# A change to a kernel

A Trainium2 kernel in raw Bass. Each change is traced through the code before it is run; then its result is given, and at the end why.

## The inputs

From the reference program:

~~~python
D_MODEL = 1024
BATCH = 1
SEQ = 256
DEPTH = 2
CHUNK = 64
N_MIXERS = 2
N_LAYERS_A = (DEPTH + N_MIXERS - 1) // N_MIXERS
N_LAYERS_B = DEPTH // N_MIXERS
CONV_A_WIDTH = 31
CONV_B_WIDTH = 3
N_GROUPS = 4
EXPERTS_PER_GROUP = 8
N_EXPERTS = N_GROUPS * EXPERTS_PER_GROUP
TOP_K = 2
D_EXPERT = D_MODEL // 2
ROUTE_BLOCK = 128
ALPHA = (2.0 * DEPTH) ** 0.25
BETA = (8.0 * DEPTH) ** -0.25
LN_EPS = 1e-5
HEAD_DIM = 64
ROPE_THETA = 10000.0
A_HEADS = 8
A_CONFIGS = ((128, 1), (512, 4), (2048, 16))
B_HEADS = 8
B_KV_HEADS = 2
B_WINDOW = 128
C_HEADS = 8
IDX_HEADS = 8
IDX_DIM = 64
TOPK_MAX = 256
QUERY_BLOCK = 128
BAND_BLOCK = 128
D_FF = 2816
DN_ALPHA = (2 * DEPTH) ** 0.25
DN_BETA = (8 * DEPTH) ** -0.25
A_W = A_HEADS * HEAD_DIM
B_QW = B_HEADS * HEAD_DIM
B_KW = B_KV_HEADS * HEAD_DIM
C_W = C_HEADS * HEAD_DIM
D_IN = sum(IN_SIZES)
_drawn_inputs = setup_inputs
def setup_inputs(seed=0):
    out = dict(first_inputs(seed))
    for name, value in second_inputs(seed + 1).items():
        if name != "x":
            out[name + "_2"] = value
    return out
def setup_inputs(seed=0):
    import zlib
    import numpy as np
    out = dict(_drawn_inputs(seed))
    spreads = {}
    factors = {'a_b_in': 6.142,
     'a_b_dw': 4.054,
     'a_ln_g': 15.743,
     'a_ln_b': 15.8,
     'a_b_out': 8.837,
     'r_b_group': 11.284,
     'r_b_expert': 7.376,
     'sink_b_2': 23.839,
     'mix_ln_b': 2.694,
     'ffn_ln_g': 2.783,
     'ffn_ln_b': 2.968}
    for name, (base, spread) in spreads.items():
        noise = np.random.default_rng([zlib.crc32(name.encode()), seed]).standard_normal(out[name].shape)
        drawn = base * np.exp(spread * noise) if base else spread * noise
        out[name] = __import__('jax').numpy.asarray(drawn.astype(out[name].dtype))
    for name, factor in factors.items():
        out[name] = (out[name] * factor).astype(out[name].dtype)
    return out
~~~

## The kernel

This version passes the check below. Parts that the changes do not touch are left out, as marked.

~~~python
from collections import namedtuple
from contextlib import ExitStack
import numpy as np
import concourse.bass as bass
from concourse import mybir
F32 = mybir.dt.float32
F32R = mybir.dt.float32r
U32 = mybir.dt.uint32
I32 = mybir.dt.int32
ALU = mybir.AluOpType
ACT = mybir.ActivationFunctionType
AX = mybir.AxisListType.X
P = 128
T = 256
D = 1024
KC = 8
# ... lines 17 to 20 left out
ALPHA = (2.0 * DEPTH) ** 0.25
# ... lines 22 to 25 left out
SLOT = 2048
NSLOT = 8
# ... lines 28 to 35 left out
SPAN = 256
# ... lines 37 to 42 stand in the diff
NVAL = 200
# ... lines 44 to 122 left out
    def mark(self, name, *label, by=1):
        if name not in self.sems:
            self.sems[name] = self.make(name)
        assert self.owner.setdefault(name, self.now) == self.now, (name, label)
        self.count[name] = self.count.get(name, 0) + by
        if self.blank:
            self.value[name, label] = self.count[name]
        assert self.value[name, label] >= self.count[name], (name, label)
        return self.sems[name], by
    def at(self, name, *label):
        if self.blank and (name, label) not in self.value:
            return None, 1
        assert self.value[name, label] > 0
        return self.sems[name], self.value[name, label]
# ... lines 137 to 149 left out
def hybrid_steps():
    out, ropes = [], []
    def raw():
        out.extend(("raw", name) for _, name in ropes if ("raw", name) not in out)
    def turn():
# ... lines 155 to 165 stand in the diff
    for f in range(2):
        proj("feat", ("k", f))
    first = [("feat", ("qi", f)) for f in range(4)] + [("vals",)] + [("feat", ("qc", f)) for f in range(4)]
    for n, step in enumerate(first):
# ... lines 170 to 183 left out
    def heads(br, fill):
# ... lines 185 to 189 left out
        def scores(j):
            turn()
            if j % 2 == 0:
                out.append(("scores", br, j // 2))
        if br == "c":
            scores(0)
# ... lines 196 to 207 stand in the diff
            if j < 3:
                scores(j + 1)
                if len(fill) > 1 and j < (1 if br == "a" else 2):
# ... lines 211 to 217 stand in the diff
                filler()
            if (br, j) == ("c", 3):
# ... lines 220 to 227 stand in the diff
                while fill:
# ... lines 229 to 241 left out
    for step in gates[7:] + branch("a"):
        proj(*step)
    return out
def program(nc, I, out):
    with ExitStack() as ctx:
        def sb(name, shape, dt=F32):
            return ctx.enter_context(nc.sbuf_tensor(name, shape, dt))
        sig = Signals(lambda name: ctx.enter_context(nc.semaphore(name)))
        mark, at = sig.mark, sig.at
        const = sb("const", [P, NCONST])
        ident = const[:, C_ID:C_ID + P]
        tri = const[:, C_TRI:C_TRI + P]
        i5 = const[:, C_I5:C_I5 + 512]
        ones = sb("ones", [P, P])
        ring = sb("ring", [P, NSLOT, SLOT])
        xa = sb("xa", [P, 2, D])
        vv = sb("vv", [P, 2, D])
# ... lines 259 to 277 left out
        small = sb("small", [P, 512])
# ... lines 279 to 289 left out
        YB = [ctx.enter_context(nc.psum_tensor(f"y{i}", [P, 512], F32)) for i in range(4)]
        WB = [ctx.enter_context(nc.psum_tensor(f"w{i}", [P, 512], F32)) for i in range(4)]
# ... lines 292 to 294 left out
        ca = small[:, 8:16]
# ... lines 296 to 321 left out
        cact = area(10496, KC, 32)
# ... lines 323 to 331 left out
        vh = zsp[:, :, :, :].rearrange("p a b t -> p (a b t)").rearrange("p (t d) -> p t d", t=2)
        vl = wsp[:, 0:2, 1, :]
# ... lines 334 to 338 left out
        oh_ = area(224, 2, 2, 32)
# ... lines 340 to 344 left out
        jk = area(504, 4, 32)
        oo = area(632, 2, 32)
        xg = area(768, 2, KC, SPAN)
        row_b = area(4864, D)
        Sg = wsp[:, 0:2, 0, 0:2 * SPAN].rearrange("p u (t n) -> p u t n", t=2)
# ... lines 350 to 371 left out
        va, vals = take(2, 512), take(2, NVAL)
# ... lines 373 to 375 left out
        raw, rot = take(2, T), take(2, T)
        gates = [take(KC, T), take(KC, T)]
        sm = take(4, 384)
        isc = take(384)
# ... lines 380 to 385 stand in the diff
        def col(name, i):
# ... lines 387 to 394 left out
        pieces, units, first = [], [], {}
# ... lines 396 to 411 left out
        def want_ada(l, cb, kc):
            wanted.append(("ada", l, cb, kc))
# ... lines 414 to 465 left out
        for kc in range(KC):
# ... lines 467 to 473 left out
        for kc in range(KC):
# ... lines 475 to 478 left out
        for kc in range(KC):
# ... lines 480 to 482 left out
        for f in range(KC):
            j, q = divmod(f, 2)
# ... lines 485 to 493 stand in the diff
        want_experts(1)
# ... lines 495 to 498 left out
        piece_of, unit_list = {}, [w for w in wanted if w[0] == "unit"]
# ... lines 500 to 515 left out
        for w in wanted:
# ... lines 517 to 521 left out
            elif w[0] == "ada":
# ... lines 523 to 529 stand in the diff
                src = I[("e_w_gate", "e_w_up")[u]][l, e_, 512 * g:512 * g + 512, :]
                piece_of[w] = len(pieces)
                assert len(pieces) % 2 == u
                pieces.append({"parts": [(lambda r: r, src.rearrange("(p k) n -> p (k n)", p=P))], "units": [],
# ... lines 534 to 581 left out
        later = ["ffn0"] + norms[norms.index("ffn1"):]
        h_bias = {"ffn0": ab_b[:, 1, :], "ffn1": colr("ffn_ln_b", 8, 8)}
        for l in range(DEPTH):
# ... lines 585 to 593 stand in the diff
# ... lines 594 to 635 left out
        def down_read(l, e_):
            return at("ring_read", "once", l, e_) if e_ in ONCE else at("ring_read", piece_of["down", l, e_, 1])
        def up_read(l, e_):
            return at("ring_read", piece_of["up", l, e_, 3])
        def gathers_at(e_):
            g = e_ // GROUP + 1
            return [(g, e_ % GROUP)] if g < E // GROUP else []
        def by_four(a):
            return a.rearrange("p (g q k) -> p g k q", g=2, k=4)
        def in_chunks(a):
            return a.rearrange("p (g k q) -> p g k q", g=2, k=4)
        def by_two(a):
            return a.rearrange("p (q c) -> p q c", c=2)
        def sync_engine(sp):
# ... lines 650 to 696 left out
            for n, piece in enumerate(pieces):
# ... lines 698 to 714 left out
                if n == FIRST_ADA:
                    sp.dma_start(xa[:, :, :], I["x"][0].rearrange("(t p) d -> p t d", p=P)).then_inc(*mark("in_x", 0, by=16))
                if n >= NSLOT:
# ... lines 718 to 723 stand in the diff
                    sp.dma_start(view(ring[:, n % NSLOT, :]), src).then_inc(*mark(f"ring{n % NSLOT}", n, by=16))
                for l in range(DEPTH):
                    if n == piece_of["down", l, E - 1, 1] and not sig.blank:
# ... lines 727 to 733 left out
        def tensor_engine(pe):
            def ada(l, cb, kc):
                n = piece_of["ada", l, cb, kc]
                if kc == 0:
                    if (l, cb) == (0, 0):
# ... lines 739 to 747 stand in the diff
                for g in range(4):
# ... lines 749 to 754 stand in the diff
                    pe.wait_ge(*at("ada_col", 0, 0))
                elif (l, cb) == (1, 0):
                    pe.wait_ge(*at("a_u", KC - 1))
# ... lines 758 to 764 stand in the diff
            def spread(l, which, banks):
                pe.wait_ge(*at("ada_col", l, 1 + which))
# ... lines 767 to 800 left out
            def router(l, n):
# ... lines 802 to 813 left out
                for t in range(2):
                    o = YB[1 + t][:, 0:40]
                    for kc in range(KC):
                        if kc % 4 == 0:
# ... lines 818 to 823 stand in the diff
            def first_two_x(i):
                def product(u, w, h, start=False):
                    for kc in range(KC):
                        if u == 0 and w == 0 and kc % 2 == 0:
                            pe.wait_ge(*(hi_done if h is hh else lo_done)(kc // 2))
                        ins = pe.matmul(a_pair(0)[u], halves(i + u)[w][:, kc * P:(kc + 1) * P], h[:, kc, :], start=start and kc == 0,
                                        stop=h is hl and kc == KC - 1)
                    return ins
# ... lines 832 to 848 left out
            def keep_busy(bank, times):
                for _ in range(times):
                    pe.matmul(bank[:, 0:T], ident, vecs[:, 0:T], start=True, stop=True)
# ... lines 852 to 944 left out
            def out_rows(key, between=lambda k: None):
                i0 = first[key]
                kept = HELD if i0 + 3 in held else 0
                for k in range(KC - 3):
                    pe.wait_ge(*low_done(i0 + k))
                    pe.wait_ge(*at("z_hi", key, k))
                    pe.wait_ge(*at("z_lo", key, k))
                    (first_tokens if i0 + k in held else row)(k, KC, i0 + k, *z_tiles(key, k))
                    between(k)
                last_rows(key, KC, lambda k: i0 + k, lambda k: z_tiles(key, k), kept)
# ... lines 955 to 1022 left out
            def mixer_b():
                i0 = first["b"]
                for f in range(KC):
# ... lines 1026 to 1034 left out
                    b = WB[2 * f % 4 + 1]
# ... lines 1036 to 1061 stand in the diff
                pe.matmul(w[:, 0:32], tri, oo[:, 1, :], start=False, stop=True).then_inc(*mark("route_pe", "ranks", l, 1))
                pe.wait_ge(*at("route_v", l, "rk1", 0))
# ... lines 1064 to 1073 stand in the diff
                    i = banks[0] % 4
                    banks[0] += 1
                    if i in freed:
                        pe.wait_ge(*at(*freed[i]))
                    freed[i] = (name, *label)
                    return WB[i]
                def gather(g, q):
# ... lines 1081 to 1098 stand in the diff
                    for h in range(2):
                        if e_ % GROUP == 0:
                            pe.wait_ge(*at("xg_s", l, g, 2 * h))
                            pe.wait_ge(*at("xg_v", l, g, 2 * h + 1))
# ... lines 1103 to 1133 left out
                def turn(e_):
                    i = e_ % 2
                    b = bank("he", l, e_)
                    pe.wait_ge(*at("hd", l, e_))
                    for c in range(2):
                        ins = pe.transpose(b[:, c * P:(c + 1) * P], hd[:, i, c * P:(c + 1) * P], ident)
                    ins.then_inc(*mark("hd_turned", l, e_))
                    if e_ % 2 == 0:
                        g, u, x0 = e_ // GROUP, (e_ // GROUP) % 2, CAP * (e_ % GROUP)
                        b = bank("ct", l, e_ // 2)
                        if e_ % GROUP == 0:
                            pe.wait_ge(*at("weighed", l, g, 1, 2))
                            pe.wait_ge(*at("same", 0))
                        for t in range(2):
                            pe.matmul(b[:, t * P:(t + 1) * P], Sg[:, u, t, x0:x0 + P], same[:, :], start=True, stop=True)
                        for t in range(2):
                            ins = pe.matmul(b[:, T:T + P], ones[:, :], Cg[:, u, t, x0:x0 + P], start=t == 0, stop=t == 1)
                        ins.then_inc(*mark("ct_turned", l, e_ // 2))
# ... lines 1152 to 1188 left out
                def spread_scale(h):
                    b = bank("row_made", h)
                    pe.wait_ge(*at("fold_b", 0))
                    for q in range(4):
# ... lines 1193 to 1203 stand in the diff
                    if l == 0 and e_ == 1:
                        ada_turn(1, 1)
# ... lines 1206 to 1481 left out
        def vector_engine(ve):
            def ada_col(l, cb):
                ve.wait_ge(*at("ada_turned", l, cb))
                src = ada_cols(l, cb)[:, :].rearrange("p (j g r) -> p j g r", j=4, g=4)[:, :, :, 0]
                dst = mcol[:, l, cb * 16:(cb + 1) * 16].rearrange("p (g j) -> p j g", g=4)
                ve.tensor_tensor(dst, src, colr("ada_b", 48 * l + 16 * cb, 16).rearrange("p (g j) -> p j g", g=4), ALU.add).then_inc(
                    *mark("ada_col", l, cb))
# ... lines 1489 to 1529 left out
                def low(u):
                    ve.wait_ge(*hi_done(u))
                    ve.tensor_tensor(hl[:, 2 * u:2 * u + 2, :], ht[:, u, :, :], hh[:, 2 * u:2 * u + 2, :].bitcast(F32),
                                     ALU.subtract).then_inc(*mark("h_lo_v", u))
# ... lines 1534 to 1542 left out
            def norm(n, gate):
# ... lines 1544 to 1546 left out
                def half(t, h):
# ... lines 1548 to 1550 left out
                    if (t, h) == (0, 0):
                        if nx >= 0:
                            ve.wait_ge(*x_done(norms[nx]))
                        else:
# ... lines 1555 to 1560 stand in the diff
                        ve.wait_ge(*at("w_used", last_unit(key)))
# ... lines 1562 to 1712 left out
            def rotary_tables():
# ... lines 1714 to 1732 left out
# ... lines 1733 to 1739 stand in the diff
                    ve.tensor_tensor(uB[:, f, 2:2 + T], WB[2 * f % 4][:, T:2 * T] if f else YB[1][:, 0:T], tmpB[:, f % 4, :],
                                     ALU.mult).then_inc(*mark("b_u", f))
                    if f in (1, 2):
                        for h in range(2):
# ... lines 1744 to 1751 stand in the diff
                    ve.tensor_scalar(zB[:, f, :], uB[:, f, 0:T], col("b_w_dw", f), None, ALU.mult).then_inc(*mark("b_conv", f, 0))
                    for i in (1, 2):
                        ve.wait_ge(*at("b_conv", f, i - 1))
# ... lines 1755 to 1766 stand in the diff
# ... lines 1767 to 1808 left out
                def both(t):
                    ve.wait_ge(*at("route_v", l, "oh0", t))
                    ve.wait_ge(*at("route_v", l, "oh1", t))
                    ve.scalar_tensor_tensor(oo[:, t, :], oh_[:, t, 0, :], 1.0, oh_[:, t, 1, :], ALU.mult, ALU.add).then_inc(
                        *mark("route_v", l, "oo", t))
                def negative(t, j):
                    ve.wait_ge(*at("route_v", l, ("gmax", "emax")[j], t))
                    ve.tensor_scalar(neg[:, t, j:j + 1], m8[:, t, j, 0:1], -1.0, None, ALU.mult).then_inc(*mark("route_v", l, f"neg{j}", t))
                def rank(t, j):
                    ve.wait_ge(*at("route_pe", "ranks", l, t))
                    b, i = (YB[3], WB[1])[t], 2 * t + j
                    ve.tensor_tensor_reduce(jk[:, i, :], oh_[:, t, j, :], b[:, 0:32], 1.0, 0.0, ALU.mult, ALU.add,
                                            rk[:, i:i + 1]).then_inc(*mark("route_v", l, f"rk{j}", t))
                def slots(t):
                    two = slice(2 * t, 2 * t + 2)
# ... lines 1824 to 1832 left out
                def choose(g, t):
                    u = g % 2
                    if g >= 2 and t == 0:
                        ve.wait_ge(*at("gathered", l, g - 2, 3))
                        ve.wait_ge(*at("ct_turned", l, 2 * (g - 2) + 1))
                    ve.wait_ge(*(at("route_v", l, "sg0", t) if g == 0 else at("route_v", l, f"sg{g}")))
                    ve.tensor_scalar(Sg[:, u, t, :], i5[:, 0:SPAN], sg[:, g, 2 * t:2 * t + 1], None, ALU.is_equal).then_inc(
# ... lines 1840 to 1846 stand in the diff
                    for name, after, make in (
                            ("w1", "e2", lambda t: ve.tensor_scalar(sc[:, t, 4:5], sc[:, t, 3:4], 1.0, None, ALU.add)),
# ... lines 1849 to 1894 left out
                choose(0, 0)
                for j in range(2):
# ... lines 1897 to 1907 stand in the diff
# ... lines 1908 to 1941 left out
                def gathered(g, q):
                    u = g % 2
                    ve.wait_ge(*at("gathered", l, g, q))
                    if g == 0:
                        ve.wait_ge(*at("route_s", "scale", l))
                    if g >= 2 and q == 1:
                        ve.wait_ge(*at("ring_read", piece_of["up", l, GROUP * (g - 2) + GROUP - 1, 3]))
                    for k in range(2):
                        kc = 2 * q + k
                        ve.tensor_scalar(xg[:, u, kc, :], bank_of(("gather", g, q))[:, SPAN * k:SPAN * k + SPAN],
                                         ab[:, 2, kc:kc + 1], ab[:, 3, kc:kc + 1], ALU.mult, ALU.add).then_inc(*mark("xg_v", l, g, q))
                order = moe_banks(l)
# ... lines 1954 to 1963 stand in the diff
                        i = e_ % 2
                        ve.wait_ge(*at("silu", l, e_))
                        b = bank_of(("up", e_))
# ... lines 1967 to 2102 left out
            def hybrid(key, l, n):
# ... lines 2104 to 2110 left out
                for s in steps:
# ... lines 2112 to 2185 left out
                    elif s[0] == "branch":
# ... lines 2187 to 2191 left out
                        for c in range(2):
# ... lines 2193 to 2200 left out
                            else:
# ... lines 2202 to 2209 stand in the diff
# ... lines 2210 to 2215 left out
                        ve.tensor_tensor(ol[:, j, :], bo[:, 0:256], oh[:, j, :].bitcast(F32), ALU.subtract).then_inc(
# ... lines 2217 to 2219 left out
# ... lines 2220 to 2226 stand in the diff
                    if c == 0:
# ... lines 2228 to 2237 left out
                if br == "b":
                    sk = sink[:, l, 2 * j:2 * j + 2, :].rearrange("p h t -> p (h t)")
                    ve.tensor_tensor(mx, mx, sk, ALU.max).then_inc(*mark("soft_v", key, br, j, "sink"))
                    ve.wait_ge(*at("soft_v", key, br, j, "sink"))
                ve.tensor_scalar(nmx, mx, -1.0, None, ALU.mult).then_inc(*mark("soft_v", key, br, j, "neg"))
                if br == "b":
# ... lines 2244 to 2249 stand in the diff
                    ve.wait_ge(*at("soft_v", key, br, j, "den"))
# ... lines 2251 to 2261 left out
            ve.tensor_copy(cact, ca.unsqueeze(2).to_broadcast([P, KC, 32])).then_inc(*mark("act_c", 0))
# ... lines 2263 to 2310 left out
        def scalar_engine(ac):
# ... lines 2312 to 2328 left out
            def to_feature_later(n):
                for t in range(2):
                    for f in range(KC):
                        ac.wait_ge(*at("n_turned", n, t, bank_end(n, t, f)))
                        ac.activation(hh[:, f, t * P:(t + 1) * P], turned_at(n, t, f), ACT.Identity, bias=h_bias[n][:, f:f + 1]).then_inc(
                            *mark("h_hi", n, t, f))
            def z_high(key, k, dst, src, *ready):
# ... lines 2336 to 2342 stand in the diff
            def mixer_a():
# ... lines 2344 to 2395 left out
                for f in range(KC):
# ... lines 2397 to 2400 left out
                    if f >= 2:
# ... lines 2402 to 2413 stand in the diff
                    ac.wait_ge(*at("w_used", i0 + 3 * f + 1))
                    ac.copy(tmpB[:, f % 4, :], (WB[2 * f % 4] if f else YB[0])[:, 0:T]).then_inc(*mark("b_raw", f))
# ... lines 2416 to 2419 left out
                        z_high("b_out", f - 1, z_tiles("b_out", f - 1)[0], zB[:, f - 1, :], "b_z", f - 1)
# ... lines 2421 to 2424 left out
            def moe(l, n):
                order = moe_banks(l)
                def bank_of(what):
                    return WB[order.index(what) % 4][:, :]
                def gathered(g, q):
                    u = g % 2
                    ac.wait_ge(*at("gathered", l, g, q))
                    if g == 0:
                        ac.wait_ge(*at("route_s", "scale", l))
                    if g >= 2 and q == 0:
                        ac.wait_ge(*at("ring_read", piece_of["up", l, GROUP * (g - 2) + GROUP - 1, 3]))
                    for k in range(2):
                        kc = 2 * q + k
                        ac.activation(xg[:, u, kc, :], bank_of(("gather", g, q))[:, SPAN * k:SPAN * k + SPAN], ACT.Identity,
                                      bias=ab[:, 3, kc:kc + 1], scale=ab[:, 2, kc:kc + 1]).then_inc(*mark("xg_s", l, g, q))
                def norm_row(name, v, h):
                    if (v, h) == (0, 0):
                        ac.wait_ge(*(down_read(l, 3) if name[0:3] == "mix" else x_done(f"mix{l}")))
                    ac.wait_ge(*at("scale_rows", name, v, h))
                    ac.activation(lnp[:, v, h * 512:(h + 1) * 512], bank_of((name, v, h)), ACT.Copy,
                                  scale=1.0 if name == "ffn1" else ALPHA).then_inc(*mark("ln_scaled", name, v, h))
# ... lines 2446 to 2543 left out
            def hybrid(key, l):
# ... lines 2545 to 2551 left out
                for s in steps:
# ... lines 2553 to 2592 left out
                    elif s[0] == "index":
                        ac.wait_ge(*at("idx_dots", key, s[1]))
                        for h in range(4 * s[1], 4 * s[1] + 4):
                            if h >= 2:
                                ac.wait_ge(*at("idx_sum", key, h - 2))
# ... lines 2598 to 2604 stand in the diff
                        ac.wait_ge(*at("soft_v", key, br, j, "neg"))
# ... lines 2606 to 2661 left out
        def pool_engine(po):
# ... lines 2663 to 2679 left out
            def mixer_a():
# ... lines 2681 to 2694 left out
# ... lines 2695 to 2714 stand in the diff
# ... lines 2715 to 2734 left out
            def hybrid(key, l):
# ... lines 2736 to 2738 left out
                for s in steps:
                    if s[0] == "raw":
# ... lines 2741 to 2744 left out
# ... lines 2745 to 2751 stand in the diff
# ... lines 2752 to 2781 left out
                hi, lo = z_tiles("b_out", f)
# ... lines 2783 to 2793 left out
        late_pe, late_ve, late_ac, late_dma, late_in, late_step = [
            ctx.enter_context(nc.semaphore("late_" + name)) for name in ("pe", "ve", "ac", "dma", "in", "step")]
# ... lines 2796 to 2799 left out
        for name, run in (("sp", sync_engine), ("pe", tensor_engine), ("ve", vector_engine), ("ac", scalar_engine), ("po", pool_engine)):
# ... lines 2801 to 2849 left out
~~~

## The check

Each version is built for the chip and then run in the instruction-level simulator with its race detector on. The run must end, and the outputs must be finite and agree with the reference within bounds. A version can fail by a data race, a semaphore race, a deadlock, NaN or inf, wrong values, a read of memory that it has not written, or a refusal by the build. The simulator fills memory that was never written with NaN and refuses most reads of bytes that still belong to an earlier tile.

## Change 1, to the kernel above

~~~diff
--- before.py
+++ after.py
@@ -37,6 +37,7 @@
 SEG = ((0, 128), (128, 384))
 ADA_ORDER = ((0, 1), (0, 2))
 ADA_AT = (0, 2, 4, 6, 8, 10, 12, 14, 16)
+ADA_V = (0, 0, 1, 2, 3, 5, 6, 7, 8)
 C_ID, C_INV, C_SAME, C_MA, C_MB, C_MC, C_IO, C_IG, C_TRI, C_I5 = 0, 128, 129, 161, 545, 929, 1313, 1345, 1377, 1505
 NFIRST = 161
 NCONST = 2017
@@ -155,11 +156,20 @@
         raw()
         out.extend(ropes)
         ropes.clear()
+    open_ = []
+    def divide():
+        out.extend(open_)
+        open_.clear()
+    def front(br, j):
+        out.append(("front", br, j))
+    def exps(br, j):
+        out.append(("exps", br, j))
+        open_.append(("divide", br, j))
     def proj(*step):
         out.append(step)
-        if step == ("va", 0):
-            raw()
-        else:
+        raw()
+        divide()
+        if step != ("va", 0):
             turn()
         if step[0] == "feat":
             ropes.append(("rope", step[1]))
@@ -196,12 +206,13 @@
         turn()
         proj(*fill.pop(0))
         raw()
-        out.append(("softmax", br, 0))
+        front(br, 0)
+        exps(br, 0)
         for j in range(4):
             if (br, j) == ("c", 0):
+                front(br, 1)
                 proj(*fill.pop(0))
-                raw()
-                out.append(("softmax", br, 1))
+                exps(br, 1)
                 points[0] -= 1
             elif (br, j) != ("a", 2):
                 filler()
@@ -211,7 +222,8 @@
                     proj(*fill.pop(0))
                     raw()
                 if (br, j) not in (("c", 0), ("b", 2)):
-                    out.append(("softmax", br, j + 1))
+                    front(br, j + 1)
+                    exps(br, j + 1)
             if (br, j) == ("a", 3):
                 proj("gate", 0, 6)
             else:
@@ -220,8 +232,11 @@
                 out.append(("scores", "b", 0, 0))
             out.append(("turned", br, j))
             if (br, j) == ("b", 2):
-                out.append(("softmax", br, 3))
-            turn()
+                front(br, 3)
+                exps(br, 3)
+                raw()
+            else:
+                turn()
             if br != "a" and j == 3:
                 out.append(("scores", "b", 0, 1) if br == "c" else ("scores", "a", 0))
             elif (br, j) == ("a", 2):
@@ -380,6 +395,7 @@
         pt = take(2, 384)
         maskc = take(384)
         stt = take(2, 2, 4)
+        ada_acc = vv[:, :, :].rearrange("p t d -> p (t d)")
         mT = vv[:, :, :].rearrange("p a (b t) -> p (a b) t", t=T)
         oh = zsp[:, :, 0, :]
         ol = zsp[:, :, 1, :]
@@ -485,9 +501,8 @@
             want_cols("b_in", I["b_w_in"][0], D + 256 * j, q)
             want_cols("b_in", I["b_w_in"][0], 2 * D + 256 * j, q)
             want_cols("b_in", I["b_w_in"][0], 256 * j, q)
-            if 1 <= f < 5:
-                for kc in range(2 * f - 2, 2 * f):
-                    want_ada(1, 2, kc)
+            for kc in range(ADA_V[f], ADA_V[f + 1]):
+                want_ada(1, 2, kc)
         want_stage("b_out")
         for k in range(KC):
             want_row("b_out", I["b_w_out"][0], k)
@@ -523,7 +538,7 @@
                 _, l, cb, kc = w
                 piece_of[w] = len(pieces)
                 pieces.append({"parts": [(lambda r: r, I["ada_w"][l, kc * P:(kc + 1) * P, cb * 2048:(cb + 1) * 2048])],
-                               "units": []})
+                               "units": [], "by_v": (l, cb) == (1, 2)})
             elif w[0] == "up":
                 _, l, e_, h = w
                 g, u = divmod(h, 2)
@@ -585,9 +600,9 @@
             for j in range(3):
                 h_bias[f"n{l}{j}"] = colr("ln_b_2", 8 * (3 * l + j), 8)
         def ada_sum(l, cb):
-            return YB[2] if (l, cb) == (0, 2) else YB[0]
+            return {(0, 2): YB[2], (1, 2): WB[1]}.get((l, cb), YB[0])
         def ada_cols(l, cb):
-            return {(0, 2): YB[3], (1, 0): WB[1]}.get((l, cb), YB[1])
+            return {(0, 2): YB[3], (1, 0): WB[1], (1, 2): WB[0]}.get((l, cb), YB[1])
         def shift_last(copy, r, g):
             f = KC - 1
             return copy(u4[32 * r:32 * r + 32, (f - CONV_V) % SHIFTED, g, :], uA[32 * g:32 * g + 32, f, r:r + UW])
@@ -718,6 +733,8 @@
                     if pieces[n - NSLOT]["units"]:
                         for i in pieces[n - NSLOT]["units"]:
                             sp.wait_ge(*low_done(i))
+                    elif pieces[n - NSLOT].get("by_v"):
+                        sp.wait_ge(*at("ada_added", n - NSLOT))
                     else:
                         sp.wait_ge(*at("ring_read", pieces[n - NSLOT].get("read", n - NSLOT)))
                 for view, src in piece["parts"]:
@@ -739,9 +756,6 @@
                         pe.wait_ge(*at("act_c", 0))
                     elif (l, cb) == (1, 1):
                         pe.wait_ge(*at("norm_v", "mix0", "gated", 0, 1))
-                    elif (l, cb) == (1, 2):
-                        pe.wait_ge(*at("act_c", 1))
-                        pe.wait_ge(*at("b_raw", 0))
                     elif (l, cb) != (0, 2):
                         pe.wait_ge(*at("ada_row", *{(0, 1): (0, 0), (1, 0): (0, 1)}[l, cb]))
                 pe.wait_ge(*at(f"ring{n % NSLOT}", n))
@@ -749,6 +763,12 @@
                     ins = pe.matmul(ada_sum(l, cb)[32 * g:32 * g + 32, :], cact[:, kc, :], ring[:, n % NSLOT, g * 512:(g + 1) * 512],
                                     start=kc == 0, stop=kc == KC - 1)
                 ins.then_inc(*mark("ring_read", n))
+            def ada_total():
+                pe.wait_ge(*at("ada_added", piece_of["ada", 1, 2, KC - 1]))
+                pe.wait_ge(*at("b_gate", 6))
+                for g in range(4):
+                    ins = pe.matmul(ada_sum(1, 2)[32 * g:32 * g + 32, :], ones[:, 0:32], ada_acc[:, g * 512:(g + 1) * 512], start=True, stop=True)
+                ins.then_inc(*mark("ring_read", "ada_v"))
             def ada_turn(l, cb):
                 pe.wait_ge(*at("ada_row", l, cb))
                 if (l, cb) == (0, 1):
@@ -758,7 +778,7 @@
                 elif (l, cb) == (1, 1):
                     pe.wait_ge(*at("route_v", 0, "fixed", 0))
                 elif (l, cb) == (1, 2):
-                    pe.wait_ge(*at("b_u", 0))
+                    pe.wait_ge(*at("b_u", 6))
                 for j in range(4):
                     ins = pe.transpose(ada_cols(l, cb)[:, j * P:(j + 1) * P], mrow[:, j * P:(j + 1) * P], ident)
                 ins.then_inc(*mark("ada_turned", l, cb))
@@ -818,6 +838,9 @@
                             pe.wait_ge(*at("route_s", "n_t", l, t, kc // 4))
                         ins = pe.matmul(o, n_t[:, t, kc, :], wr_n[:, kc, :], start=kc == 0, stop=kc == KC - 1)
                     ins.then_inc(*mark("route_pe", "logits", l, t))
+                if l == 0:
+                    for kc in range(2):
+                        ada(1, 1, kc)
                 pe.wait_ge(*at("route_v", l, "oo", 0))
                 pe.matmul(YB[3][:, 0:32], tri, oo[:, 0, :], start=True, stop=True).then_inc(*mark("route_pe", "ranks", l, 0))
                 router_scale(l)
@@ -1036,26 +1059,25 @@
                     if f >= 2:
                         pe.wait_ge(*at("b_gate", f - 2))
                     proj(b[:, 0:T], i0 + 3 * f + 2)
-                    if 1 <= f < 5:
-                        for kc in range(2 * f - 2, 2 * f):
-                            ada(1, 2, kc)
-                    if f == 6:
-                        ada_turn(1, 2)
                     if f == 3:
                         pe.wait_ge(*at("x_part", 1, 1))
                         spread(1, 0, YB[2:4])
                 pe.wait_ge(*at("gate_wide", 1, 0, 1))
-                pe.wait_ge(*at("ada_col", 1, 2))
-                out_rows("b_out")
+                def between(k):
+                    if k == 2:
+                        ada_total()
+                    elif k == 4:
+                        ada_turn(1, 2)
+                out_rows("b_out", between)
             def moe(l, n):
                 key = ("moe", l)
                 router(l, n)
                 b = YB[3]
                 if l == 0:
-                    for kc in range(2):
+                    for kc in range(2, 5):
                         ada(1, 1, kc)
                 else:
-                    keep_busy(WB[0], 3)
+                    keep_busy(WB[0], 1)
                 pe.wait_ge(*at("route_v", l, "oo", 1))
                 w = WB[1]
                 pe.matmul(w[:, 0:32], ones[:, :], oo[:, 0, :], start=True, stop=False)
@@ -1064,10 +1086,8 @@
                 pe.matmul(b[:, 64:96], ones[:, :], oo[:, 0, :], start=True, stop=False)
                 pe.matmul(b[:, 64:96], ones[:, :], oo[:, 1, :], start=False, stop=True).then_inc(*mark("route_pe", "counts", l))
                 if l == 0:
-                    for kc in range(2, 4):
+                    for kc in range(5, KC):
                         ada(1, 1, kc)
-                else:
-                    keep_busy(WB[0], 4)
                 banks = [0]
                 freed = {}
                 def bank(name, *label):
@@ -1081,18 +1101,33 @@
                     u = g % 2
                     b = bank("xg_v" if q % 2 else "xg_s", l, g, q)
                     if q == 0:
-                        pe.wait_ge(*at("chosen", l, g))
-                    if g == 0 and q == 3:
-                        pe.wait_ge(*at("route_s", "scale", l))
+                        pe.wait_ge(*at("chosen", l, g, "whole", 1))
                     for k in range(2):
                         kc = 2 * q + k
                         for t in range(2):
                             for j, a in enumerate((vh, vl)):
-                                if g == 0 and kc % 4 == 0:
-                                    pe.wait_ge(*(at("route_s", "v_hi", l, t, kc // 4) if j == 0 else at("v_lo", l, t, kc // 4)))
                                 ins = pe.matmul(b[:, SPAN * k:SPAN * k + SPAN], a[:, t, kc * P:(kc + 1) * P], Sg[:, u, t, :],
                                                 start=t == 0 and j == 0, stop=t == 1 and j == 1)
                     ins.then_inc(*mark("gathered", l, g, q))
+                def gather_first():
+                    dsts = [bank("xg_v" if q % 2 else "xg_s", l, 0, q) for q in range(4)]
+                    for t in range(2):
+                        pe.wait_ge(*at("chosen", l, 0, "whole", t))
+                        for kc in range(KC):
+                            if kc % 4 == 0:
+                                pe.wait_ge(*at("route_s", "v_hi", l, t, kc // 4))
+                            if kc == 6:
+                                pe.wait_ge(*at("route_s", "scale", l))
+                            o = dsts[kc // 2][:, SPAN * (kc % 2):SPAN * (kc % 2) + SPAN]
+                            pe.matmul(o, vh[:, t, kc * P:(kc + 1) * P], Sg[:, 0, t, :], start=t == 0 and kc % 2 == 0, stop=False)
+                    for kc in range(KC):
+                        for t in range(2):
+                            if kc % 4 == 0:
+                                pe.wait_ge(*at("v_lo", l, t, kc // 4))
+                            o = dsts[kc // 2][:, SPAN * (kc % 2):SPAN * (kc % 2) + SPAN]
+                            ins = pe.matmul(o, vl[:, t, kc * P:(kc + 1) * P], Sg[:, 0, t, :], start=False, stop=t == 1)
+                        if kc % 2:
+                            ins.then_inc(*mark("gathered", l, 0, kc // 2))
                 def up(e_):
                     g, u, x0 = e_ // GROUP, (e_ // GROUP) % 2, CAP * (e_ % GROUP)
                     b = bank("hd", l, e_)
@@ -1193,11 +1228,7 @@
                         c = 4 * h + q
                         ins = pe.matmul(b[:, q * P:(q + 1) * P], ab_b[:, 0, c:c + 1].to_broadcast([P, P]), ident, start=True, stop=True)
                     ins.then_inc(*mark("scale_rows", h))
-                for q in range(4):
-                    gather(0, q)
-                if l == 0:
-                    for kc in range(4, KC):
-                        ada(1, 1, kc)
+                gather_first()
                 for e_ in range(E + 3):
                     if e_ < E:
                         up(e_)
@@ -1555,6 +1586,8 @@
                             ve.wait_ge(*at("bias_v", 2))
                         if gate is None:
                             ve.wait_ge(*at("gate_wide", int(n[3]), 0, 1))
+                        if n == "mix1":
+                            ve.wait_ge(*at("ring_read", "ada_v"))
                     if (t, h) != (1, 1):
                         ve.wait_ge(*at("y_part", key, t, h))
                     else:
@@ -1733,7 +1766,16 @@
                 ve.tensor_scalar(cos[:, :], cos[:, :], -2.0, 1.0, ALU.mult, ALU.add).then_inc(*mark("angle", 10))
             def mixer_b():
                 i0 = first["b"]
-                ve.tensor_copy(cact, ca.unsqueeze(2).to_broadcast([P, KC, 32])).then_inc(*mark("act_c", 1))
+                def add_ada(kc):
+                    n = piece_of["ada", 1, 2, kc]
+                    ve.wait_ge(*at(f"ring{n % NSLOT}", n))
+                    if kc == 0:
+                        ve.wait_ge(*at("n_turned", "ffn0", 1, KC - 1))
+                        ve.tensor_scalar(ada_acc, ring[:, n % NSLOT, :], ca[:, 0:1], None, ALU.mult).then_inc(*mark("ada_added", n))
+                    else:
+                        ve.wait_ge(*at("ada_added", piece_of["ada", 1, 2, kc - 1]))
+                        ve.scalar_tensor_tensor(ada_acc, ring[:, n % NSLOT, :], ca[:, kc:kc + 1], ada_acc, ALU.mult, ALU.add).then_inc(
+                            *mark("ada_added", n))
                 for f in range(KC):
                     weight_lows(ve, i0 + 3 * f + 5)
                     ve.wait_ge(*at("b_raw", f))
@@ -1744,8 +1786,6 @@
                             new_x("ffn0", f - 1, h)
                     if f == 4:
                         spread(1, 0, None)
-                    if f == KC - 1:
-                        ada_col(1, 2)
                     ve.wait_ge(*at("b_u", f))
                     if f == 0:
                         ve.wait_ge(*at("b_pad", 0))
@@ -1755,12 +1795,15 @@
                         ve.scalar_tensor_tensor(zB[:, f, :], uB[:, f, i:i + T], col("b_w_dw", i * 8 + f), zB[:, f, :], ALU.mult,
                                                 ALU.add).then_inc(*mark("b_conv", f, i))
                     weight_lows(ve, i0 + min(3 * f + 6, 3 * KC + 2))
+                    for kc in range(ADA_V[f], ADA_V[f + 1]):
+                        add_ada(kc)
                     ve.wait_ge(*at("b_conv", f, 2))
                     ve.wait_ge(*at("b_gate", f))
                     ve.tensor_tensor(zB[:, f, :], zB[:, f, :], gbB[:, f, :], ALU.mult).then_inc(*mark("b_z", f))
                 for k in range(KC):
                     weight_lows(ve, first["b_out"] + min(k + AHEAD + 1, KC))
-                    if k == 3:
+                    if k == 6:
+                        ada_col(1, 2)
                         fold_mix(1)
             def moe(l, n):
                 def v(label, make):
@@ -1840,7 +1883,11 @@
                         *mark("chosen", l, g, t))
                     ve.wait_ge(*at("chosen", l, g, t))
                     ve.scalar_tensor_tensor(Sg[:, u, t, :], i5[:, 0:SPAN], sg[:, g, 2 * t + 1:2 * t + 2], Sg[:, u, t, :].bitcast(F32),
-                                            ALU.is_equal, ALU.add).then_inc(*mark("chosen", l, g))
+                                            ALU.is_equal, ALU.add).then_inc(*mark("chosen", l, g, "whole", t))
+                def row_low(t, h):
+                    ve.wait_ge(*at("route_s", "v_hi", l, t, h))
+                    ve.tensor_tensor(in_chunks(vl[:, t, :])[:, h, :, :], by_four(vv[:, t, :])[:, h, :, :],
+                                     in_chunks(vh[:, t, :].bitcast(F32))[:, h, :, :], ALU.subtract).then_inc(*mark("v_lo", l, t, h))
                 def slots_of(g):
                     v((f"sg{g}",), lambda: ve.tensor_scalar(sg[:, g, :], sg[:, 0, :], -float(SPAN) * g, None, ALU.add))
                 def token_weights():
@@ -1897,11 +1944,11 @@
                     rank(1, j)
                 slots(1)
                 choose(0, 1)
+                for h in range(2):
+                    for t in range(2):
+                        row_low(t, h)
                 done[0] = done[1] = "sg0"
                 prior[0] = ("sg0", 1)
-                slots_of(1)
-                for t in range(2):
-                    choose(1, t)
                 ve.wait_ge(*at("route_pe", "counts", l))
                 v(("cnt",), lambda: ve.tensor_copy(cnt[:, :], YB[3][:, 64:96]))
                 if l == 0:
@@ -1954,10 +2001,13 @@
                 def bank_of(what):
                     return WB[order.index(what) % 4][:, :]
                 gathered(0, 1)
+                slots_of(1)
+                gathered(0, 3)
                 token_weights()
-                gathered(0, 3)
                 weigh(0, 0)
                 weigh(0, 1)
+                for t in range(2):
+                    choose(1, t)
                 other_slots()
                 for e_ in range(E + 3):
                     if e_ < E:
@@ -2202,8 +2252,10 @@
                                 ve.scalar_tensor_tensor(g, g, 1.0, bb, ALU.add, ALU.mult).then_inc(*mark("merged_v", key, br, f))
                     elif s[0] == "scores":
                         lows(3)
-                    elif s[0] == "softmax":
+                    elif s[0] == "front":
                         softmax(key, l, s[1], s[2])
+                    elif s[0] == "divide":
+                        softmax_end(key, s[1], s[2])
                     elif s[0] == "finish":
                         _, br, j = s
                         bo = WB[3]
@@ -2220,7 +2272,7 @@
             def softmax(key, l, br, j):
                 u = j % 2
                 mask = {"c": maskc, "b": const[:, C_MB:C_MB + 384], "a": const[:, C_MA:C_MA + 384]}[br]
-                mx, dn = stt[:, u, 0, :], stt[:, u, 1, :]
+                mx = stt[:, u, 0, :]
                 c = "cba".index(br) * 4 + j
                 for q in range(2):
                     ve.wait_ge(*at("scores", key, br, j // 2))
@@ -2244,6 +2296,11 @@
                     t4 = small[:, 176 + 4 * u:180 + 4 * u]
                     ve.wait_ge(*at("soft_v", key, br, j, "neg"))
                     ve.tensor_tensor(t4, nmx, sk, ALU.add).then_inc(*mark("soft_v", key, br, j, "t4"))
+            def softmax_end(key, br, j):
+                u = j % 2
+                dn = stt[:, u, 1, :]
+                if br == "b":
+                    t4 = small[:, 176 + 4 * u:180 + 4 * u]
                     ve.wait_ge(*at("soft_sink", key, br, j))
                     ve.wait_ge(*at("soft_e", key, br, j))
                     ve.tensor_tensor(dn, dn, t4, ALU.add).then_inc(*mark("soft_v", key, br, j, "den"))
@@ -2336,7 +2393,7 @@
                 ac.wait_ge(*at(*ready))
                 ac.copy(dst, src).then_inc(*mark("z_hi", key, k))
             def ada_row(l, cb):
-                ac.wait_ge(*at("ring_read", piece_of["ada", l, cb, KC - 1]))
+                ac.wait_ge(*(at("ring_read", "ada_v") if (l, cb) == (1, 2) else at("ring_read", piece_of["ada", l, cb, KC - 1])))
                 if (l, cb) != (0, 0):
                     ac.wait_ge(*at("ada_turned", *((l, cb - 1) if cb else (0, 2))))
                 ac.copy(mrow, ada_sum(l, cb)[:, :]).then_inc(*mark("ada_row", l, cb))
@@ -2402,12 +2459,12 @@
                         weight_highs(ac, first["a_out"] + f + 1)
             def weight_out(key):
                 for k in range(KC):
+                    if key == "b_out" and k == 3:
+                        ada_row(1, 2)
                     weight_highs(ac, first[key] + min(k + AHEAD + 1, KC))
             def mixer_b():
                 i0 = first["b"]
                 for f in range(KC):
-                    if f == 5:
-                        ada_row(1, 2)
                     weight_highs(ac, i0 + 3 * f + 4)
                     if f >= 4:
                         ac.wait_ge(*at("b_u", f - 4))
@@ -2598,7 +2655,7 @@
                             ac.activation(sm[:, h % 2, :], YB[h % 4][:, 0:384], ACT.Relu).then_inc(*mark("idx_relu", key, h))
                     elif s[0] == "scores":
                         highs(3)
-                    elif s[0] == "softmax":
+                    elif s[0] == "exps":
                         _, br, j = s
                         u = j % 2
                         nmx, dn = small[:, 160 + 4 * u:164 + 4 * u], stt[:, u, 1, :]
@@ -2695,20 +2752,15 @@
                 po.tensor_tensor(rsd, var, nhalf.to_broadcast([P, 2]), ALU.pow).then_inc(*mark("a_rsd", 0))
                 for f in range(KC):
                     z_low("a_out", f, hl[:, f, :], sqA[:, f, :], hh[:, f, :])
-            def row_lows(l, n):
+            def row_factors(l, n):
                 for t in range(2):
                     po.wait_ge(*at("rstd", n, t))
                     po.tensor_scalar(nm[:, t:t + 1], mv[:, t, 0:1], rs[:, t:t + 1], -1.0, ALU.mult, ALU.mult).then_inc(*mark("shifted", n, t))
                     if t == 0:
                         norm_part(n, 1)
-                for t in range(2):
-                    for h in range(2):
-                        po.wait_ge(*at("route_s", "v_hi", l, t, h))
-                        po.tensor_tensor(in_chunks(vl[:, t, :])[:, h, :, :], by_four(vv[:, t, :])[:, h, :, :],
-                                         in_chunks(vh[:, t, :].bitcast(F32))[:, h, :, :], ALU.subtract).then_inc(*mark("v_lo", l, t, h))
             def moe(l, n):
                 norm_part(n, 0)
-                row_lows(l, n)
+                row_factors(l, n)
                 po.wait_ge(*at("he", l, 12))
                 po.wait_ge(*down_read(l, 9))
                 new_x("mix0" if l == 0 else "mix1")
@@ -2745,7 +2797,7 @@
                         if r >= 2:
                             po.wait_ge(*at("roped", key, ropes[r - r % 2 - 1]))
                         po.tensor_tensor(rot[:, r % 2, :], raw[:, r % 2, :], cos[:, :], ALU.mult).then_inc(*mark("roped_cos", key, s[1]))
-                    elif s[0] == "softmax":
+                    elif s[0] == "divide":
                         _, br, j = s
                         u = j % 2
                         rd = small[:, 192 + 4 * u:196 + 4 * u]
~~~

### Trace

1. The hunks, in order.
- ADA_V is added.
- `hybrid_steps` splits softmax into front, exps and divide.
- `ada_acc` becomes a view of `vv`.
- `want_ada(1,2,kc)` is re-paced, and its pieces get `by_v`.
- `ada_sum(1,2)` moves to WB[1] and `ada_cols(1,2)` to WB[0].
- SP waits `ada_added` for those slots.
- TensorE drops two waits of `ada(1,2)`, gains `ada_total`, and `ada_turn(1,2)` waits `b_u` 6.
- The router takes `ada(1,1,0..1)`; moe takes 2..4 and 5..7; `keep_busy` shrinks.
- `out_rows` gets `between`.
- `gather(0,q)` becomes `gather_first` over WB[0..3].
- The `mix1` norm waits `ring_read "ada_v"`.
- VectorE gains `add_ada` and `row_low`, moves `ada_col(1,2)`, and gets `"whole", t` labels and a new order of `slots_of(1)` and `choose(1,t)`.
- ScalarE moves `ada_row(1,2)`.
- Pool loses the `v_lo` writes and normalises under "divide".

2. ADA_V pacing. Ranges `ADA_V[f]..ADA_V[f+1]` are: f=0 none, f=1 kc 0, f=2 kc 1, f=3 kc 2, f=4 kc 3 and 4, f=5 kc 5, f=6 kc 6, f=7 kc 7. All eight pieces occur once, in the piece list and in VectorE alike. Each `add_ada` waits its ring semaphore and the previous sum. The slot is released by `ada_added` of that same piece. The label is marked for each of the eight, so this closes.

3. Is `vv` free while it is `ada_acc`? kc 0 waits `n_turned ffn0 1 7`, the last transpose of the normalised rows. The next visible writer, the norm of `mix1`, now waits `ring_read "ada_v"`, incremented after the four matmuls that read `ada_acc`. `ca` is `small[:, 8:16]`, which the removed `act_c` 1 copy also read at this point. Closed for the printed users.

4. WB[1] for `ada_total`: the last use in `mixer_b` with f=6 is WB[12%4+1]=WB[1], and f=7 uses WB[2] and WB[3]. `pe.wait_ge(*at("b_gate", 6))` covers the gate's read of WB[1]. WB[0] holds f=6's first pair; the `b_u` 6 wait covers VectorE's read, and `b_u` 6 itself follows `b_raw` 6. Out shapes are 32 x 512 at partitions 32g, one bank each. The sum over 128 partitions through `ones[:, 0:32]` replaces the eight accumulating matmuls and is the same quantity in fp32.

5. Can the b_out chain lock? `out_rows` runs `between` for k=0..4. At k=2 TensorE waits `ada_added` of kc 7 and `b_gate` 6, both issued in VectorE and other work before b_out. ScalarE stops at its k=3 in `ada_row(1,2)` until `ada_v`, having already issued highs beyond row 2. At k=4 TensorE needs `ada_row`, which needs the k=2 step and `ada_turned` (1, 1), marked in the first moe. VectorE reaches `ada_col` at k=6, after issuing lows past row 4. No cycle is formed.

6. The softmax split. For c: front 0, exps 0, front 1, `proj` (which emits divide 0), exps 1. The u=0 and u=1 halves of `stt` stay apart. For b after j=2: front 3, exps 3, then `raw` without divide; the `proj` of the following filler emits divide 3 before `turned`. That filler's body is left out, so the b end is not fully visible. `t4` is recomputed as a view in `softmax_end`, and `dn` is defined there too, so no name is missing.

7. `ada(1,1,0..1)` inside the router writes YB[0]. The logits above wait every `n_t` half, so the turned banks have been read by then. The `cact` bytes are no longer rewritten late, and nothing printed reads them after `ada(1,1)`.

8. `row_low` on VectorE waits `v_hi`, then subtracts two SBUF inputs, both legal. `v_lo` now has one owner, as Pool's marks are deleted. `choose(1,t)` after `weigh` still precedes TensorE's `gather(1,·)` wait on `"whole", 1`, the last mark of the group.

9. Accumulation flags in `gather_first`. Each bank holds two kc of 256 columns. `start=t == 0 and kc % 2 == 0` clears the bank's bits once; the odd kc finds its bits clear and overwrites, as the Trainium skill's PSUM page describes for two groups with disjoint columns in one bank. Later passes accumulate. The four open groups lie in four different banks. The flags are sound.

10. Bank freedom in `gather_first`. `banks = [0]` and `freed` is empty, so `dsts` is WB[0], WB[1], WB[2], WB[3] with no freed wait. Question: who still reads these banks? `w = WB[1]` received the `ranks` of t=1, and VectorE's `rank(1, j)` reads `(YB[3], WB[1])[t]`, that is `WB[1][:, 0:32]`.

The removed wait was `at("chosen", l, g)`. That label was marked for t=0 and again for t=1, so its value was the later count. VectorE's order is `choose(0, 0)`, then `for j in range(2): rank(1, j)`, then `slots(1)`, then `choose(0, 1)`. The old wait therefore came after both reads of WB[1].

11. The new order by hand, l=0. TensorE issues ranks 1, waits `rk1` of t=0 only, issues counts and `ada(1,1,5..7)`, then waits `at("chosen", l, 0, "whole", 0)`. That is the second `chosen` increment, from `choose(0, 0)`, before `rank(1, 0)` in VectorE's queue. It then waits `v_hi` (l, 0, 0), a ScalarE mark, and issues kc 0 and 1 into WB[0].

kc=2 issues `start=True` into `WB[1][:, 0:256]`, with no further wait. `route_s scale` comes only at kc=6, and `"whole", 1` only at t=1.

So `rank(1, 0)` and `rank(1, 1)` may still be reading `WB[1][:, 0:32]` as TensorE overwrites it. The columns overlap and the bank and quadrants are the same. For l=1 there are not even the ada matmuls between.

12. Could `v_hi` close it indirectly? ScalarE's `v_hi` lines are left out. It rounds `vv` into `vh`, which depends on the norm rows and not on ranks; no printed line makes ScalarE wait `rk1` of t=1. The `ranks` wait orders VectorE's read after TensorE's earlier write, not before its later one. Nothing printed orders the pair.

13. Weighing. The ada move, the softmax split and `row_low` close on the printed lines, apart from the omitted filler. The one open fault is the shortened wait on `chosen`, which lets the first gather reach WB[1] before the rank of the second token tile is read. The forecast is a data race between a TensorE write and a VectorE read of WB[1], with finite wrong ranks as a later consequence. The remaining doubt is a left-out ScalarE wait.

Verdict before the run: it fails with a data race (chance of passing: 13 in 100).

### Result

The version failed with a data race.

~~~text
PsumBankConflict: PSUM bank conflict (core 0): PE WRITE(w1) and the earlier DVE READ(w1) both use PSUM bank 5, partitions 0-31, and nothing orders them: the earlier instruction is DVE instruction #227 and engine PE is only synchronized with DVE instructions through #224.
Prior Instruction I-17423 : DVE TENSOR_TENSOR_REDUCE wait:S[route_pe]>=11 out=[dt.float32@arena_set+600:[[13312, 128], [1, 32]], dt.float32@arena_set+483:[[13312, 128], [1, 1]]] in=[dt.float32@arena_set+320:[[13312, 128], [1, 32]], dt.float32@w1_set:[[512, 128], [1, 32]], 0, 1] isa_opcode=174 verify=True op_name=TENSOR_TENSOR_REDUCE rd1_en=True subdim=0 shape=CustomDveShape.TTSS imm2=0.0 row=1 perf_max=0 stateful=False 
Current Instruction I-2923 :  PE Matmult out=[dt.float32@w1_set:[[512, 128], [1, 256]]] in=[dt.float32r@wsp_set:[[6144, 128], [1, 256]], dt.float32r@zsp_set+256:[[2048, 128], [1, 128]]] start_tensor_calc=True stop_tensor_calc=False tile_size=(128, 128) tile_position=(0, 0) 
~~~

## Trying a fix

Steps 10 and 11 found it. `out` at `arena+600` is `jk` row 3 (504 + 3*32), so DVE #227 is `rank(1, 1)` reading `w1`. The PE matmul reads `zsp+256`, which is `vh` at `kc` 2. PE is synchronized only through DVE #224. A repair must wait for `rk1` of token tile 1 before that write.

~~~diff
--- before.py
+++ after.py
@@ -1117,4 +1117,6 @@
                             if kc % 4 == 0:
                                 pe.wait_ge(*at("route_s", "v_hi", l, t, kc // 4))
+                            if (t, kc) == (0, 2):
+                                pe.wait_ge(*at("route_v", l, "rk1", 1))
                             if kc == 6:
                                 pe.wait_ge(*at("route_s", "scale", l))
~~~

The label `rk1`, 1 is marked by `rank(1, 1)`, the last printed read of WB[1] before the gather, so both rank reads precede the write. That rank needs only `ranks` of tile 1, which TensorE issued earlier, so no cycle forms. The remaining risk lies in left-out code: readers of WB[2] or WB[3] that the old wait covered, and a late reader of `vv` such as `new_x` beside `add_ada`. Chance of passing: 72 in 100.

The patched version stopped with an error in the simulator.

~~~text
RuntimeError: I-2948: start=False matmul into w0 outside an open accumulation group in that PSUM bank (none started, already stopped, or the data belongs to another group): missing start=True?
~~~

### A second try, on top of the first

The first fault is gone: the rank race no longer shows, and a second fault that it hid does. In `gather_first` both `kc` of a bank share one group, opened by the single `start=True` on the even `kc` of `t` 0. The low pass sets `stop=t == 1` for each `kc`. So `kc` 0, `t` 1 stops the group of `w0`, and `kc` 1, `t` 0 follows with `start=False`. Counting each wait as one instruction from I-2923 (`kc` 2 in the first run), that matmul is I-2948. The low pass in change 1 brings this in, and every bank has the slip. A second `start=True` would clear the bank's written-bits and lose the high sums, so the stop must come only at `t` 1 of the odd `kc`.

~~~diff
--- before.py
+++ after.py
@@ -1128,5 +1128,5 @@
                                 pe.wait_ge(*at("v_lo", l, t, kc // 4))
                             o = dsts[kc // 2][:, SPAN * (kc % 2):SPAN * (kc % 2) + SPAN]
-                            ins = pe.matmul(o, vl[:, t, kc * P:(kc + 1) * P], Sg[:, 0, t, :], start=False, stop=t == 1)
+                            ins = pe.matmul(o, vl[:, t, kc * P:(kc + 1) * P], Sg[:, 0, t, :], start=False, stop=t == 1 and kc % 2 == 1)
                         if kc % 2:
                             ins.then_inc(*mark("gathered", l, 0, kc // 2))
~~~

Each of the four banks now has one start, on its first matmul, and one stop, on the matmul that marks `gathered`, before any reader. The chip's sums do not depend on the stop flag. The simulator accepted the `start=False` of `kc` 1 in the high pass, so one group may span both column halves. What remains is left-out code, such as a late read of `vv` by `new_x` or the pacing of the softmax steps. Chance of passing: 77 in 100.

The patched version passed the check.

The run confirms that the patched version passes the check; it was not run on a chip. The new wait cures the race and holds back only the matmuls from `kc` 2 on. "A repair must wait for `rk1` of token tile 1" is too strong: a wait on a later VectorE mark, such as that of `choose(0, 1)`, would also order the pair. The second edit changes only the stop flag, so on trn2 the sums stay as they were and that edit only quiets the check. "the stop must come only at `t` 1 of the odd `kc`" is too strong: finishing one half's group before starting the other would also do. Neither edit was tested alone in a passing run.

## Why change 1 failed

The rule that decides the race is that two engines on one bank and quadrant need an order between them; it is in the message and in the Trainium skill's PSUM page. Before the change the later `chosen` mark, from `choose(0, 1)`, put both rank reads ahead of every gather. By that page a real overlap raises an error and mostly gives the reader wrong data, so the ranks would be at risk on a chip whenever the two accesses coincide, and also when the write lands before the read; that was not run.

The second fault has another rule: the simulator lets a `start=False` matmul without `skip_group_check` write a bank only while an accumulation group is open there, and the stop of such a matmul on one column half closes the group for the other half too. By the same page the stop flag has no observable effect on trn2, and the first matmul's cleared bits already let both halves accumulate. That fault is one of the check, not of the chip's sums.

The trace in hindsight. The forecast of a data race was right, and steps 10 and 11 decided it: the empty `freed`, the first wait, which now ends at `"whole", 0`, and `kc` 2 as the first write to WB[1].

Step 9 followed the start flags and the written-bits, which is enough for the chip's sums, but it left out the stop of the low pass. "The flags are sound" did not hold for the check, as the first try's run showed. For the same reason step 13 was wrong to call the shortened wait "the one open fault".

Step 12 rested on left-out ScalarE lines for `v_hi`; the failing run settles that they give no order after `rank(1, 1)`. Step 6 rested on the left-out filler and step 5 on an unprinted AHEAD. The patched version keeps both parts and passed, so neither the softmax split nor the b_out chain stopped it. The finite wrong ranks of step 13 did not show in any run.

To carry over. When a wait on a label marked once per tile is split into one wait per tile, list every read and write, in PSUM or SBUF, that the later mark used to cover, and check what the earlier-started instructions now read or write against that list. Where two column halves of a bank share one start, follow the stop flags through every pass too.
